# A change to a kernel

A Trainium2 kernel in raw Bass. Each change is traced through the code before it is run; then its result is given, and at the end why.

## The inputs

From the reference program:

~~~python
D_MODEL = 1024
BATCH = 1
SEQ = 256
DEPTH = 2
DEC_BATCH = 8
DEC_SEQ = 16
PAST_LEN = 128
CHUNK = 64
H_A = 4
DH_A = 64
H_B = 4
DK_B = 64
DV_B = 128
GATE_RANK = 16
GATE_TAU = 16.0
GLA_BLOCK = 64
H_C = 4
DH_C = 64
H_IDX = 4
D_IDX = 64
TOPK_MAX = 256
D_FF = 2816
SB_BLOCK = 128
DSA_BLOCK = 64
MACARON_W = 0.5
EPS = 1e-6
MIX_WIDTH = H_A * DH_A + H_B * DV_B + H_C * DH_C
IN_COLS = (H_A * DH_A, H_A * DH_A, H_A * DH_A,
           H_B * DK_B, H_B * DK_B, H_B * DV_B, H_B * DV_B, GATE_RANK,
           H_C * DH_C, DH_C, DH_C, H_IDX * D_IDX, D_IDX, H_IDX)
D_IN = sum(IN_COLS)
SPLIT_POINTS = tuple(int(v) for v in np.cumsum(IN_COLS)[:-1])
kernel_name = 'hybrid_stream_encoder_step'
_drawn_inputs = setup_inputs
def setup_inputs(seed: int = 0) -> dict:
    key = jax.random.key(seed)
    ks = jax.random.split(key, 24)
    nrm = lambda k, shape, s: jax.random.normal(k, shape, jnp.float32) * s
    return {
        'x_prompt': nrm(ks[0], (BATCH, SEQ, D_MODEL), 1.0),
        'x_sample': nrm(ks[1], (DEC_BATCH, DEC_SEQ, D_MODEL), 1.0),
        'cache_k_sb': nrm(ks[2], (DEPTH, DEC_BATCH, PAST_LEN, H_A, DH_A), 1.0),
        'cache_v_sb': nrm(ks[3], (DEPTH, DEC_BATCH, PAST_LEN, H_A, DH_A), 1.0),
        'cache_k_dsa': nrm(ks[4], (DEPTH, DEC_BATCH, PAST_LEN, DH_C), 1.0),
        'cache_v_dsa': nrm(ks[5], (DEPTH, DEC_BATCH, PAST_LEN, DH_C), 1.0),
        'cache_k_idx': nrm(ks[6], (DEPTH, DEC_BATCH, PAST_LEN, D_IDX), 1.0),
        'state_gla': nrm(ks[7], (DEPTH, DEC_BATCH, H_B, DK_B, DV_B), 0.5),
        'c_prompt': nrm(ks[8], (BATCH, D_MODEL), 1.0),
        'c_sample': nrm(ks[9], (DEC_BATCH, D_MODEL), 1.0),
        'w_ada': nrm(ks[10], (DEPTH, D_MODEL, 9 * D_MODEL), 0.5 * D_MODEL ** -0.5),
        'b_ada': nrm(ks[11], (DEPTH, 9 * D_MODEL), 0.01),
        'norm_gains': 1.0 + nrm(ks[12], (DEPTH, 6, D_MODEL), 0.05),
        'w_ffn1_in': nrm(ks[13], (DEPTH, D_MODEL, 2 * D_FF), D_MODEL ** -0.5),
        'w_ffn1_out': nrm(ks[14], (DEPTH, D_FF, D_MODEL), D_FF ** -0.5),
        'w_ffn2_in': nrm(ks[15], (DEPTH, D_MODEL, 2 * D_FF), D_MODEL ** -0.5),
        'w_ffn2_out': nrm(ks[16], (DEPTH, D_FF, D_MODEL), D_FF ** -0.5),
        'w_in': nrm(ks[17], (DEPTH, D_MODEL, D_IN), D_MODEL ** -0.5),
        'w_gla_gate': nrm(ks[18], (DEPTH, GATE_RANK, H_B * DK_B), GATE_RANK ** -0.5),
        'b_gla_gate': nrm(ks[19], (DEPTH, H_B * DK_B), 0.1),
        'gla_norm': 1.0 + nrm(ks[20], (DEPTH, H_B * DV_B), 0.05),
        'w_out': nrm(ks[21], (DEPTH, MIX_WIDTH, D_MODEL), MIX_WIDTH ** -0.5),
    }
def setup_inputs(seed=0):
    import zlib
    import numpy as np
    out = dict(_drawn_inputs(seed))
    spreads = {}
    factors = {}
    for name, (base, spread) in spreads.items():
        noise = np.random.default_rng([zlib.crc32(name.encode()), seed]).standard_normal(out[name].shape)
        drawn = base * np.exp(spread * noise) if base else spread * noise
        out[name] = __import__('jax').numpy.asarray(drawn.astype(out[name].dtype))
    for name, factor in factors.items():
        out[name] = (out[name] * factor).astype(out[name].dtype)
    return out
~~~

## The kernel

This version passes the check below. Parts that the changes do not touch are left out, as marked.

~~~python
from contextlib import ExitStack
import concourse.bass as bass
from concourse import mybir
ALU = mybir.AluOpType
ACT = mybir.ActivationFunctionType
F32 = mybir.dt.float32
F32R = mybir.dt.float32r
AX = mybir.AxisListType.X
P = 128
EPS = 1e-6
MACARON_W = 0.5
GATE_TAU = 16.0
# ... lines 13 to 18 left out
        self.sem = ctx.enter_context(nc.semaphore(name))
        self.per_layer, self.step, self.start, self.before = per_layer, step, start, before
    def credit(self, engine):
        engine.sem_inc(self.sem, self.start)
    def at(self, layer, n):
        return layer * (self.per_layer * self.step) + (n * self.step + (self.start + self.before * self.step))
def encoder_program(nc, T):
    x_prompt, x_sample = T["x_prompt"], T["x_sample"]
    _, SEQ, D = x_prompt.shape
    B, S, _ = x_sample.shape
    DEPTH, _, PAST, HA, DH = T["cache_k_sb"].shape
    HB, DK, DV = T["state_gla"].shape[2:]
# ... lines 31 to 37 left out
    NP, NS = SEQ, B * S
    N = NP + NS
    TT = N // P
    KD = D // P
    KF = FF // P
    CH = 64
    LP = 32
    NBP = NP // LP
    NK = PAST + 2 * S
    PAIRS = B // 2
# ... lines 48 to 52 left out
    NU = 24
# ... lines 54 to 58 left out
    TM_W = 128 * len(TM_TILES)
    U_F1IN, U_F1OUT = 0, KF
    U_WIN = U_F1OUT + KF // 2
    U_WOUT = U_WIN + NU // 2
    U_F2IN = U_WOUT + KD // 2
    U_F2OUT = U_F2IN + KF
    UNITS = U_F2OUT + KF // 2
    assert UNITS % 2 == 0
    WOUT_CHUNKS = (6, 0, 2, 4)
    TILES = (2, 0, 1)
# ... lines 69 to 71 left out
    ADA_BANK, ADA_BANK_B = 6, 7
# ... lines 73 to 97 left out
    with ExitStack() as ctx:
# ... lines 99 to 110 left out
        act_hi = place("act_hi", [P, KD, N], F32R)
        act_lo = place("act_lo", [P, KD, N], F32R)
# ... lines 113 to 128 left out
        ones_v = place("ones_v", [P, P])
# ... lines 130 to 139 left out
        ones_row = place("ones_row", [P, 256])
        mixing_at = cursor[0]
        rstd = place("rstd", [P, N])
        sq = place("sq", [P, 2, N])
        sumsq = place("sumsq", [P, N])
        scaled = place("scaled", [P, N])
# ... lines 146 to 152 left out
        def overlay(offset):
            at = [arena + offset]
            def put(name, shape, dt=F32):
                size = 4
                for n in shape[1:]:
                    size *= n
                t = nc.alloc_sbuf_tensor_at(name, shape, dt, offset=at[0])
                at[0] += (size + 31) // 32 * 32
                assert at[0] <= nc.sbuf_usable_end, (name, at[0] - nc.sbuf_usable_end)
                return t
            return put
        put = overlay(0)
# ... lines 165 to 170 left out
        put = overlay(KF * N * 4 * 2 + 3 * D * 4)
        square_out = put("square_out", [P, D])
        put = overlay(KF * N * 4)
        y = put("y", [P, KD, NP])
        put = overlay(0)
# ... lines 176 to 179 left out
        put = overlay(KF * N * 4)
# ... lines 181 to 185 left out
        put = overlay(0)
# ... lines 187 to 190 left out
        phase = NU * N * 4 + TT * TM_W * 4 + 2 * N * 4
        tile_at = lambda u: u * N * 4
        k_sb_raw = nc.alloc_sbuf_tensor_at("k_sb_raw", [P, B, 2 * P], F32, offset=stage_at)
        kc_raw = nc.alloc_sbuf_tensor_at("kc_raw", [P, B, 2, DH], F32, offset=stage_at + 8192)
        ki_raw = nc.alloc_sbuf_tensor_at("ki_raw", [P, B, 2, DH], F32, offset=stage_at + 12288)
        assert stage_end - stage_at == 16384
        put = overlay(phase)
        kcT = put("kcT", [P, B, P])
        kiT = put("kiT", [P, B, P])
        vc_past = put("vc_past", [P, B, 2, DH])
        qc_bd = put("qc_bd", [P, 2, B, 32])
        qi_bd = put("qi_bd", [P, 2, B, 32])
        vc_new = put("vc_new", [P, 2, DH])
        score_at = [phase + 4096 * 3 + 2048 * 2 + 512]
# ... lines 205 to 209 left out
        put = overlay(dsa_at)
        relu_p = put("relu_p", [P, 2, N])
        relu_s = put("relu_s", [P, PAIRS, NK])
        w_sel = scaled[:, 0:P]
        put = overlay(score_at[0])
# ... lines 215 to 219 left out
        gstate = nc.alloc_sbuf_tensor_at("gstate", [P, B, 2, DV], F32, offset=stage_at)
        put = overlay(phase)
        kaT = put("kaT", [P, 2, B, P])
        va_past = put("va_past", [P, B, 2 * P])
        put("apart", [P, 2, B, 32])
        rest = put("rest", [P, HA, N + 2])
        rest_s = put("rest_s", [P, PAIRS, NK + 1])
        last_std = put("last_std", [P, N])
# ... lines 228 to 233 stand in the diff
        sample_rows = keep_s[:].rearrange("p i k -> p (i k)")[:, 0:PAIRS * P]
        put = overlay(tile_at(VB))
        keep = put("keep", [P, HA, N])
        put = overlay(tile_at(QA))
        gla_out = put("gla_out", [P, HB, N])
        assert U_WOUT % 2 == 1
# ... lines 240 to 246 stand in the diff
        q_in = U[:, QI:QI + 2, :]
        q_dec = U[:, QB:QB + 4, :].rearrange("p (c e) n -> p c e n", e=2)
        decay = cumdecay
        put = overlay(tile_at(QC))
        states = put("states", [P, NBP, 2, DV])
        ps = ctx.enter_context(nc.psum_tensor("ps", [P, 8, 512], F32))
        def sig(name, per_layer, step=1, start=0, before=0):
            return Signal(ctx, nc, name, per_layer, step, start, before)
        sem = lambda name: ctx.enter_context(nc.semaphore(name))
# ... lines 256 to 269 left out
        hi_ready = sig("hi_ready", UNITS)
        lo_ready = sig("lo_ready", UNITS, start=2)
        unit_used = sig("unit_used", UNITS, start=2)
# ... lines 273 to 348 left out
        att_read = sig("att_read", 2)
        past_turned = sig("past_turned", 1)
        sample_rows_mm = sig("sample_rows_mm", 1)
        sample_rows_ready = sig("sample_rows_ready", 1)
        pv_mm = sig("pv_mm", 6)
        mix_hi = sig("mix_hi", 3)
        mix_lo = sig("mix_lo", 3)
# ... lines 356 to 367 left out
        att_mm = sig("att_mm", 2)
        att_ready = sig("att_ready", 2)
        kv_mm = sig("kv_mm", 2)
# ... lines 371 to 378 stand in the diff
        gla_hi = sig("gla_hi", HB)
        gla_lo = sig("gla_lo", HB)
        rows_stored = sig("rows_stored", 10, 16)
# ... lines 382 to 387 left out
            c, e = h // 2, h % 2
            return ps[:, 4 + 2 * c, e * NP:(e + 1) * NP], ps[:, 5 + 2 * c, e * NS:(e + 1) * NS]
        def sample_logits(i):
# ... lines 391 to 396 stand in the diff
        TM_BANK = (2, 3, 0, 2, 3, 0)
        def half_columns(slot):
            return w_ada_slot[slot][:].rearrange("p a n -> p (a n)").rearrange("p (k n) -> p k n", n=512)
        def per_seq(component):
            return mod[:, component, :, 1:NSEQ].unsqueeze(3).broadcast_to([P, KD, B, S])
        def wait_y(engine, l, nth, k):
            if k < TT - 1:
                engine.wait_ge(y_done.sem, y_done.at(l, nth * (TT - 1) + k + 1))
            else:
                engine.wait_ge(unit_used.sem, unit_used.at(l, (U_WIN, U_F2IN, UNITS)[nth]))
# ... lines 407 to 420 left out
        def _(sp):
# ... lines 422 to 442 left out
            for l in range(DEPTH):
# ... lines 444 to 488 left out
                for u, chunk in enumerate(WOUT_CHUNKS):
                    slot = (U_WOUT + u) % 2
                    slot_free(U_WOUT + u)
                    for half in range(2):
                        row = (chunk + half) * P
                        sp.dma_start(w_raw[slot][:, half * 1024:(half + 1) * 1024],
                                     T["w_out"][l, row:row + P, :]).then_inc(raw_landed[slot].sem, 16)
# ... lines 496 to 507 left out
        def _(pool):
# ... lines 509 to 552 left out
            for l in range(DEPTH):
# ... lines 554 to 586 left out
                def ada_gap(n, layer, components, u0):
# ... lines 588 to 591 left out
                    for k, units in ((3, 3), (4, 6), (5, 8), (6, 8)):
                        pool.wait_ge(unit_used.sem, unit_used.at(l, u0 + units))
# ... lines 594 to 629 left out
                pool.tensor_tensor(k_out, k_out, k, ALU.mult).then_inc(k_out_ready.sem, 1)
                pool.tensor_tensor(k_in[:], k_in[:], k, ALU.mult)
                pool.tensor_tensor(q_in, q_in, q, ALU.mult).then_inc(qk_ready.sem, 1)
# ... lines 633 to 660 left out
                pool.wait_ge(states_ready.sem, states_ready.at(l, NBP))
                pass_gate()
                for c in range(2):
                    pool.dma_start(T["new_gla_p"][l, 0, 2 * c:2 * c + 2].rearrange("h k v -> (h k) v"),
                                   states[:, NBP - 1, c, :]).then_inc(states_stored.sem, 16)
                for h in range(HB):
# ... lines 667 to 669 left out
                    pool.wait_ge(gla_copied.sem, gla_copied.at(l, h + 1))
                    pool.tensor_tensor(gla_out[:, h, :], gla_out[:, h, :], U[:, RB + h, :], ALU.mult).then_inc(gla_gated.sem, 1)
                pool.wait_ge(states_ready.sem, states_ready.at(l, NBP + 1))
# ... lines 673 to 678 left out
                pool.wait_ge(gla_gated.sem, gla_gated.at(l, HB))
                pool.wait_ge(gla_mm.sem, gla_mm.at(l, HB))
                pool.wait_ge(rows_stored.sem, rows_stored.at(l, 10))
                pool.wait_ge(states_stored.sem, states_stored.at(l, 4))
                pool.wait_ge(unit_used.sem, unit_used.at(l, U_WOUT + 2))
# ... lines 684 to 691 left out
        def _(act):
# ... lines 693 to 698 left out
            eps_col = small[:, 0:1]
            def sum_x(k):
                act.activation(square_out[:], x[:, TILES[k], :], ACT.Square, scale=float(D) ** -0.5, accum_out=st(k, X_SUM))
                act.drain()
                act.activation(st(k, X_STD), st(k, X_SUM), ACT.Sqrt, bias=eps_col).then_inc(x_std.sem, 1)
# ... lines 704 to 707 left out
            def ada_pair(n):
# ... lines 709 to 711 left out
                act.activation(ada_rows_b[:], ps[:, ADA_BANK_B, 0:256], ACT.Copy).then_inc(ada_rows_ready, 1)
# ... lines 713 to 721 left out
            for l in range(DEPTH):
                def split_hi(u, slot):
                    act.wait_ge(raw_landed[slot].sem, raw_landed[slot].at(l, 0) + (u // 2 + 1) * 32)
                    act.wait_ge(unit_used.sem, unit_used.at(l, 0) + (u - 1))
                    act.activation(w_hi[slot][:], w_raw[slot][:], ACT.Copy).then_inc(hi_ready.sem, 1)
                def split_first_hi(u, units_done):
                    act.wait_ge(raw_landed[u % 2].sem, raw_landed[u % 2].at(l, 0) + (u // 2 + 1) * 32)
                    act.wait_ge(unit_used.sem, unit_used.at(l, units_done))
                    act.activation(first_hi[:], w_raw[u % 2][:], ACT.Copy).then_inc(hi_ready.sem, 1)
                def split_hi_in_loop(j, u):
                    slot = u % 2
                    act.wait_ge(raw_landed[slot].sem, raw_landed[slot].at(l, 0) + (j * 16 + (u // 2 + 1) * 32))
                    act.wait_ge(unit_used.sem, unit_used.at(l, 0) + (j + (u - 1)))
                    act.activation(w_hi[slot][:], w_raw[slot][:], ACT.Copy).then_inc(hi_ready.sem, 1)
                def modulate(nth):
                    folded = ((FOLD_HEAD, FOLD_F2)[l], FOLD_F1[l], FOLD_GAP1[l])[nth]
                    act.wait_ge(gain_folded, folded)
                    for f in range(KD):
# ... lines 740 to 749 left out
                        act.activation(y[:, f, :], prompt_chunk(f), ACT.Identity, scale=scale, bias=shift).then_inc(y_ready.sem, 1)
# ... lines 751 to 754 left out
                def square_y_right(nth, k):
# ... lines 756 to 760 left out
                    act.activation(st(k, Y_STD), st(k, RIGHT_SUM), ACT.Sqrt, bias=st(k, LEFT_MEAN)).then_inc(y_std.sem, 1)
# ... lines 762 to 765 left out
                def square_x_right(nth, k):
# ... lines 767 to 771 left out
                    act.activation(st(k, X_STD), st(k, X_SUM), ACT.Sqrt, bias=st(k, X_LEFT_MEAN)).then_inc(x_std.sem, 1)
# ... lines 773 to 791 left out
                def hidden(u0, h0, j, s, copy_ada=None):
# ... lines 793 to 795 left out
                    act.wait_ge(unit_used.sem, unit_used.at(l, u0 + s + 1) + j)
                    act.wait_ge(hidden_ready.sem, hidden_ready.at(l, h0 + s - 1) + j)
# ... lines 798 to 825 left out
                def w_in_unit(n, meanwhile=None):
# ... lines 827 to 829 left out
                    act.wait_ge(unit_used.sem, unit_used.at(l, U_WIN + n + 1))
                    act.activation(U[:, WIN_TILES[n], :], ps[:, win_bank(n), 0:N], ACT.Copy).then_inc(u_even.sem, 1)
                def softplus():
# ... lines 833 to 838 left out
                    act.activation(cumdecay[:], cumdecay[:], ACT.Ln, bias=1.0).then_inc(softplus_ready.sem, 1)
# ... lines 840 to 861 left out
                def exponentials():
                    act.wait_ge(neg_max_ready.sem, neg_max_ready.at(l, 1))
                    for h in range(HA):
                        for t, cols in enumerate((slice(0, P), slice(P, N))):
                            ins = act.activation(dsa_w[:, h, cols], dsa_w[:, h, cols], ACT.Exp, scale=QSCALE,
                                                 bias=small[:, 8 + 4 * t + h:9 + 4 * t + h],
# ... lines 868 to 870 left out
                    for i in range(PAIRS):
                        ins = act.activation(dsa_sw[:, i, :], sample_logits(i), ACT.Exp, scale=QSCALE,
                                             bias=small[:, 16 + i:17 + i], accum_out=small[:, 32 + i:33 + i])
# ... lines 874 to 898 left out
                def copy_sample_values_and_rows():
                    act.wait_ge(pv_mm.sem, pv_mm.at(l, 3))
                    for h in range(2):
                        rows = slice(64 * h, 64 * h + 64)
# ... lines 903 to 910 left out
                def mix_prompts(c):
                    act.wait_ge(pv_mm.sem, pv_mm.at(l, 3 + c + 1))
                    act.activation(act_hi[:, c, 0:NP], ps[:, SB_PV_BANK + c, 0:NP], ACT.Copy).then_inc(mix_hi.sem, 1)
                def mix_samples():
                    act.wait_ge(pv_mm.sem, pv_mm.at(l, 6))
                    for h in range(2):
                        rows = slice(64 * h, 64 * h + 64)
                        ins = act.activation(act_hi[rows, 0:2, NP:N].rearrange("p c (b t) -> p c b t", t=S),
# ... lines 919 to 940 left out
                act.activation(act_hi[:, 6:8, :], dsa_out[:], ACT.Copy).then_inc(dsa_hi.sem, 1)
                for h in range(HA):
                    act.wait_ge(z_mm.sem, z_mm.at(l, 5 + h + 1))
# ... lines 944 to 954 stand in the diff
                def square_and_scale(h):
                    act.wait_ge(gla_mm.sem, gla_mm.at(l, h + 1))
                    prompt, sample = gla_banks(h)
                    act.activation(gla_sqs[h][:, 0:NP], prompt, ACT.Square)
                    act.activation(gla_sqs[h][:, NP:N], sample, ACT.Square).then_inc(gla_sq.sem, 1)
                    gain = params_t[:, 120 + h:121 + h]
                    act.activation(gla_out[:, h, 0:NP], prompt, ACT.Identity, scale=gain)
                    act.activation(gla_out[:, h, NP:N], sample, ACT.Identity, scale=gain).then_inc(gla_copied.sem, 1)
# ... lines 963 to 969 left out
                square_and_scale(3)
                mix_prompts(0)
                mix_prompts(1)
# ... lines 973 to 987 stand in the diff
                    act.wait_ge(gate_tr.sem, gate_tr.at(l, 2 + n + 1))
                    if n == 0:
                        act.wait_ge(gate_spread.sem, gate_spread.at(l, 2))
                    act.activation(gate_tok[:, n, :], ps[:, 6:8, :].rearrange("p a n -> p (a n)"), ACT.Copy).then_inc(gate_read.sem, 1)
                    if n == 0:
                        split_first_hi(U_F2IN, U_WOUT + 1)
# ... lines 994 to 1012 left out
        def _(dve):
# ... lines 1014 to 1022 left out
            def norm_x(k):
                dve.reciprocal(st(k, X_RSTD), st(k, X_STD))
                dve.drain()
                dve.tensor_scalar(own_tok[TILES[k]], x[:, TILES[k], :], st(k, X_RSTD), None, ALU.mult).then_inc(x_normed.sem, 1)
# ... lines 1027 to 1029 left out
            def ada(n, component, bias_at, bank=ADA_BANK_B):
                dve.wait_ge(ada_tr, n + 1)
                dst = mod[:, bass.ds(component, 1), :, :].rearrange("p a (q j) s -> p (a q) j s", j=2)
                bias = params_t[:, bass.ds(bias_at, 8)].rearrange("p (q j) -> p q j", j=2)
# ... lines 1034 to 1067 left out
            for l in range(DEPTH):
                def split_lo(g, slot):
                    dve.wait_ge(hi_ready.sem, hi_ready.at(l, 1) + g)
                    dve.tensor_tensor(w_lo[slot][:], w_raw[slot][:], w_hi[slot][:].bitcast(F32), ALU.subtract).then_inc(lo_ready.sem, 1)
# ... lines 1072 to 1134 left out
                def add_y(nth, k):
# ... lines 1136 to 1139 left out
                    for ready, cols in ((x_left_ready, slice(0, 512)), (x_ready, slice(512, 1024))):
                        dve.scalar_tensor_tensor(out=x[:, tile, cols], in0=own_tok[tile][:, cols], scalar=st(k, Y_RSTD),
                                                 in1=x[:, tile, cols], op0=ALU.mult, op1=ALU.add).then_inc(ready.sem, 1)
# ... lines 1143 to 1153 left out
                def normalise(k, normed, cols):
                    tile = TILES[k]
                    dve.tensor_scalar(own_tok[tile][:, cols], x[:, tile, cols], st(k, X_RSTD), None, ALU.mult).then_inc(normed.sem, 1)
# ... lines 1157 to 1187 left out
                def hidden(u0, h0, j, s):
                    split_lo(j + (u0 + s + 1), (u0 + s + 1) % 2)
                    dve.wait_ge(silu_ready.sem, silu_ready.at(l, h0 + s + 1) + j)
# ... lines 1191 to 1267 left out
                def w_in_unit(n, meanwhile=None):
# ... lines 1269 to 1271 left out
                    dve.wait_ge(unit_used.sem, unit_used.at(l, U_WIN + n + 1))
# ... lines 1273 to 1280 left out
                def mix_low_prompts(c):
                    dve.wait_ge(mix_hi.sem, mix_hi.at(l, c + 1))
                    dve.tensor_tensor(act_lo[:, c, 0:NP], ps[:, SB_PV_BANK + c, 0:NP], act_hi[:, c, 0:NP].bitcast(F32),
                                      ALU.subtract).then_inc(mix_lo.sem, 1)
                def mix_low_samples():
                    dve.wait_ge(mix_hi.sem, mix_hi.at(l, 3))
                    for h in range(2):
                        rows = slice(64 * h, 64 * h + 64)
                        v = lambda t: t[rows, 0:2, NP:N].rearrange("p c (b t) -> p c b t", t=S)
                        ins = dve.tensor_tensor(v(act_lo), sample_view(rows, h, SB_SAMPLE_BANK), v(act_hi).bitcast(F32), ALU.subtract)
                    ins.then_inc(mix_lo.sem, 1)
# ... lines 1292 to 1350 left out
                def select_own_weights():
                    prompt_rounds(5)
                    dve.wait_ge(wsel_mm.sem, wsel_mm.at(l, 1))
                    dve.tensor_tensor(w_sel[:].rearrange("p (i k) -> p i k", k=32), ps[:, 6, 0:P].rearrange("p (i k) -> p i k", k=32),
                                      own_step[:].unsqueeze(1).broadcast_to([P, PAIRS, 32]), ALU.mult).then_inc(wsel_ready.sem, 1)
# ... lines 1356 to 1361 left out
                def prompt_logits():
# ... lines 1363 to 1370 left out
                    dve.tensor_scalar(small[:, 8:16], small[:, 8:16], -QSCALE, None, ALU.mult).then_inc(neg_max_ready.sem, 1)
# ... lines 1372 to 1375 left out
                def prompt_weights():
# ... lines 1377 to 1379 left out
                    dve.tensor_scalar(small[:, 16:20], small[:, 16:20], -QSCALE, None, ALU.mult).then_inc(neg_max_ready.sem, 1)
# ... lines 1381 to 1389 left out
                def sample_weights():
# ... lines 1391 to 1393 left out
                    dve.tensor_tensor(dsa_sw[:], dsa_sw[:], small[:, 32:36].unsqueeze(2).broadcast_to([P, PAIRS, NK]),
                                      ALU.mult).then_inc(weights_ready.sem, 1)
# ... lines 1396 to 1421 left out
                dve.tensor_scalar(off[:], left[:], TAKEN_BELOW, LOGIT_OFF, ALU.is_gt, ALU.mult).then_inc(off_ready.sem, 1)
# ... lines 1423 to 1430 left out
                for kind in range(2):
                    dve.wait_ge(att_mm.sem, att_mm.at(l, kind + 1))
                    for e in range(2):
                        for t in ((0, 1), (2,))[kind]:
                            ins = dve.tensor_tensor(att_v[:, t, :, e, :],
                                                    ps[:, 4 + 2 * kind + e, t % 2 * 256:t % 2 * 256 + 256].rearrange("p (c n) -> p c n", n=P),
                                                    gla_mask[:, kind, :].unsqueeze(1).broadcast_to([P, 2, P]), ALU.mult)
                    ins.then_inc(att_ready.sem, 1)
                dve.wait_ge(kv_mm.sem, kv_mm.at(l, 1))
                for n in range(NBP):
                    for c in range(2):
# ... lines 1442 to 1444 left out
                        else:
                            end = LP * n + LP - 1
                            ins = dve.scalar_tensor_tensor(out=states[:, n, c, :], in0=states[:, n - 1, c, :],
                                                           scalar=decay[:, c, end:end + 1], in1=kv, op0=ALU.mult, op1=ALU.add)
                    ins.then_inc(states_ready.sem, 1)
# ... lines 1450 to 1453 left out
                for h in range(HA):
# ... lines 1455 to 1458 left out
                    for a, b, at in ((0, P, 0), (P, N, P + 1)):
                        dve.tensor_tensor_scan(rest[:, h, at:at + b - a][:, ::-1], keep[:, h, a:b][:, ::-1], ones_row[:, 0:b - a],
                                               1.0, ALU.mult, ALU.mult)
# ... lines 1462 to 1467 left out
                dve.drain()
                for i in range(PAIRS):
# ... lines 1470 to 1479 stand in the diff
                                      ALU.subtract).then_inc(gla_lo.sem, 1)
                dve.wait_ge(dsa_hi.sem, dsa_hi.at(l, 1))
# ... lines 1482 to 1491 stand in the diff
                        end = NP + S * b + S - 1
                        ins = dve.scalar_tensor_tensor(out=gstate_new[:, b, c, :], in0=gstate[:, b, c, :],
                                                       scalar=decay[:, c, end:end + 1],
# ... lines 1495 to 1506 stand in the diff
                dve.wait_ge(rows_stored.sem, rows_stored.at(l, 10))
                dve.wait_ge(states_stored.sem, states_stored.at(l, 4))
                spread_gate(1)
                split_lo(U_WOUT + 3, (U_WOUT + 3) % 2)
# ... lines 1511 to 1538 left out
        def _(pe):
            for never_zero in (unit_used, params_tr, kt_tr, gate_mm):
# ... lines 1541 to 1578 left out
            def ada_quarters(n, quarters, bank=ADA_BANK):
                for q in quarters:
                    ada_quarter(n, q, 16 * ada_loads(4 * n + q), ADA_SLOT[n][q], bank)
# ... lines 1582 to 1604 left out
            pe.transpose(ps[:, ADA_BANK_B, 0:P], ada_rows[:, 0:P], ident[:]).then_inc(left_tr, 1)
            shift_rows(2)
            def right_shift(f):
                if f == 1:
                    shift_rows(3)
                if f == 2:
                    pe.wait_ge(ada_rows_ready, 2)
                    pe.wait_ge(left_mod_ready, 1)
                    pe.transpose(ps[:, ADA_BANK_B, 0:P], ada_rows[:, P:2 * P], ident[:]).then_inc(ada_tr, 1)
            for l in range(DEPTH):
# ... lines 1615 to 1632 left out
                def hidden(u0, h0, norm, j, s, first=False, between=None):
                    split_ready(j + (u0 + s))
                    pe.wait_ge(hidden_ready.sem, hidden_ready.at(l, h0 + s - 1) + j)
                    hi, lo = (first_hi, first_lo) if first else (w_hi[(u0 + s) % 2], w_lo[(u0 + s) % 2])
                    column_tiles(IN_BANK[s % 2], hi, lo, (0, 1024), P, norm, between=between).then_inc(unit_used.sem, 1)
# ... lines 1638 to 1650 left out
                def tile_products(slot, tile, src_hi, src_lo, chunk, kc, first, last):
                    tok = slice(tile * P, (tile + 1) * P)
                    a, al = src_hi[:, chunk, tok], src_lo[:, chunk, tok]
                    cols = [slice(kc * 1024 + half * 512, kc * 1024 + half * 512 + 512) for half in range(2)]
                    for half in range(2):
                        pe.matmul(y_half(tile, half), a, w_hi[slot][:, cols[half]], start=first, stop=False)
                    for half in range(2):
                        pe.matmul(y_half(tile, half), al, w_hi[slot][:, cols[half]], start=False, stop=False)
                    for half in range(2):
                        m = pe.matmul(y_half(tile, half), a, w_lo[slot][:, cols[half]], start=False, stop=last)
                    return m
                def gates_to_tokens(nth, n):
                    if n == 0:
                        folded = ((FOLD_F1[0], FOLD_GAP3)[l], FOLD_F1[l], FOLD_GAP2[l])[nth]
                        pe.wait_ge(gain_folded, folded)
                    else:
                        pe.wait_ge(gate_read.sem, gate_read.at(l, 2 * nth + 1))
                        pe.wait_ge(gate_spread.sem, gate_spread.at(l, nth + 1))
                    for f in range(KD):
                        rows = mod[:, 3 * nth + 2, f, 0:1].broadcast_to([P, P]) if n == 0 else spare_tok[:, f * P:(f + 1) * P]
                        m = pe.transpose(ps[:, 6 + f // 4, (f % 4) * P:(f % 4 + 1) * P], rows, ident[:])
                    m.then_inc(gate_tr.sem, 1)
                def last_two(u, chunks, src_hi, src_lo, nth, ready, turn_gates=None):
                    def products(n, k):
                        for kc in range(2):
                            m = tile_products((u + n) % 2, TILES[k], src_hi, src_lo, chunks[n] + kc, kc, False, False)
                        return m
                    def last_products(k, halves=range(2)):
                        tok, slot = slice(TILES[k] * P, (TILES[k] + 1) * P), (u + 1) % 2
                        for half in halves:
                            out = y_half(TILES[k], half)
                            for kc in range(2):
                                a, al = src_hi[:, chunks[1] + kc, tok], src_lo[:, chunks[1] + kc, tok]
                                cols = slice(kc * 1024 + half * 512, kc * 1024 + half * 512 + 512)
                                pe.matmul(out, a, w_hi[slot][:, cols], start=False, stop=False)
                                pe.matmul(out, a, w_lo[slot][:, cols], start=False, stop=False)
                                m = pe.matmul(out, al, w_hi[slot][:, cols], start=False, stop=(kc == 1))
# ... lines 1688 to 1699 left out
                    products(0, 2).then_inc(unit_used.sem, 1)
                    last_products(1).then_inc(y_done.sem, 1)
                    if nth == 2 and l == LAST:
                        last_products(2).then_inc(unit_used.sem, 1)
# ... lines 1704 to 1708 left out
                    transpose_samples(banks, range(4))
                    pe.wait_ge(x_normed.sem, x_normed.at(l, TT * nth + 1))
                    transpose_samples(banks, range(4, KD)).then_inc(sample_tr.sem, 1)
# ... lines 1712 to 1717 stand in the diff
                    transpose_prompts(0, range(4, KD))
                    pe.wait_ge(x_left_normed.sem, x_left_normed.at(l, TT * nth + 3))
                    for g in range(4):
                        if g == 2:
# ... lines 1722 to 1728 stand in the diff
                        pe.wait_ge(hidden_ready.sem, hidden_ready.at(l, h0 + KF - 2 + n))
                        for kc in range(2):
                            m = tile_products(u0 % 2, tile, hid_hi, hid_lo, kc, kc, kc == 0, False)
                    m.then_inc(unit_used.sem, 1)
                    gates_to_tokens(nth, 0)
                    for u in range(1, units - 2):
                        split_ready(u0 + u)
                        for kc in range(2):
                            for tile in TILES:
                                m = tile_products((u0 + u) % 2, tile, hid_hi, hid_lo, 2 * u + kc, kc, False, False)
                        m.then_inc(unit_used.sem, 1)
                    gates_to_tokens(nth, 1)
# ... lines 1741 to 1769 left out
                def w_in_unit(n, midway=None):
# ... lines 1771 to 1777 left out
                    column_tiles(win_bank(n), hi, lo, (0, P), 256, 1, midway).then_inc(unit_used.sem, 1)
# ... lines 1779 to 1949 left out
                def key_values(banks, tile, halves):
                    for half in range(2):
                        for c in range(2):
                            for e in range(2):
                                for g in range(4):
                                    rows = slice(32 * g, 32 * g + 32)
                                    at = (half * 2 + c) * P
                                    m = pe.matmul(ps[64 * e:64 * e + 64, banks + g, at:at + P],
                                                  k_rows[rows, halves + half, P * c + 64 * e:P * c + 64 * e + 64],
                                                  TM[rows, tile(half), TM_VB + (2 * c + e) * P:TM_VB + (2 * c + e + 1) * P], start=True, stop=True)
                    m.then_inc(kv_mm.sem, 1)
# ... lines 1961 to 1963 left out
                key_values(0, lambda half: half, 0)
# ... lines 1965 to 1975 left out
                for c in range(2):
# ... lines 1977 to 1984 left out
                    for b in range(B):
                        out = ps[:, 5 + 2 * c, 0:2 * NS].rearrange("p (e n) -> p e n", e=2)[:, :, S * b:S * b + S]
                        m = pe.matmul(out, gstate[:, b, c, :], q_dec[:, c, :, NP + S * b:NP + S * b + S],
                                      start=False, stop=(b == B - 1), skip_group_check=True)
                    m.then_inc(att_read.sem, 1)
                pe.wait_ge(states_ready.sem, states_ready.at(l, NBP))
# ... lines 1991 to 1993 left out
                def add_states(c):
                    for n in range(1, NBP):
                        out = ps[:, 4 + 2 * c, :].rearrange("p (e n) -> p e n", e=2)[:, :, LP * n:LP * n + LP]
                        m = pe.matmul(out, states[:, n - 1, c, :], q_dec[:, c, :, LP * n:LP * n + LP],
                                      start=False, stop=(n == NBP - 1), skip_group_check=True)
                    m.then_inc(gla_mm.sem, 2)
# ... lines 2000 to 2008 stand in the diff
                    for i in range(PAIRS):
                        for b2 in range(2):
                            for c in range(2):
                                at = 64 * b2 + 32 * c
                                m = pe.matmul(ps[at:at + 32, 0, i * P:(i + 1) * P], sb_swT[:, i, at:at + 32],
                                              va_past[:, 2 * i + b2, P * c:P * c + P], start=True, stop=True)
                    m.then_inc(sample_rows_mm.sem, 1)
                def new_values_and_turn():
                    pe.wait_ge(wt_ready.sem, wt_ready.at(l, 5))
                    for c in range(2):
                        new_w = snT.rearrange("p i (b2 r) -> p (i b2) r", b2=2)[:, :, 32 * c:32 * c + 32]
                        out = ps[:, SB_SAMPLE_BANK, :].rearrange("p (b r) -> p b r", b=B)[:, :, 32 * c:32 * c + 32]
                        pe.matmul(out, TM[:, 2, TM_VA + P * c:TM_VA + P * c + P], new_w, start=(c == 0), stop=False,
                                  skip_group_check=True)
                    pe.wait_ge(sample_rows_ready.sem, sample_rows_ready.at(l, 1))
                    for i in range(PAIRS):
                        m = pe.matmul(ps[:, SB_SAMPLE_BANK, i * P:(i + 1) * P], sample_rows[:, i * P:(i + 1) * P], ident[:],
                                      start=False, stop=(i == PAIRS - 1), skip_group_check=True)
                    m.then_inc(pv_mm.sem, 1)
# ... lines 2028 to 2030 left out
                add_states(1)
                pe.wait_ge(keep_ready.sem, keep_ready.at(l, 5))
# ... lines 2033 to 2068 stand in the diff
                if l < LAST:
                    for g in range(len(LOOP_F2)):
                        four_hidden(U_F2IN, KF, 2, 4 * g, lambda qs: ada_quarters(N_F2 + g, qs), N_F2 + g,
# ... lines 2072 to 2110 left out
~~~

## The check

Each version is built for the chip and then run in the instruction-level simulator with its race detector on. The run must end, and the outputs must be finite and agree with the reference within bounds. A version can fail by a data race, a semaphore race, a deadlock, NaN or inf, wrong values, a read of memory that it has not written, or a refusal by the build. The simulator fills memory that was never written with NaN and refuses most reads of bytes that still belong to an earlier tile. The race detector takes semaphore waits and drains, with what follows from them, as order. Queue order serves between TensorE's matmuls and transposes, except in the row-tile case below; on another engine it does not order a compute instruction's write after an earlier compute instruction's read, whatever the distance. It also counts as data races, when nothing orders them, two engines on one PSUM bank and 32-partition quadrant, reads included; two matmuls from different row tiles of one tiling mode into one bank and quadrant; and two Pool instructions in which different Q7 cores both read or both write the same 16 partitions, the cores being counted from each operand's start partition. A wait on an engine's compute instruction covers its earlier compute instructions. Most reads of SBUF or PSUM bytes last written under another tensor's name are refused, padding included.

## Change 1, to the kernel above

~~~diff
--- before.py
+++ after.py
@@ -228,6 +228,7 @@
         put = overlay(phase)
         sb_wT = put("sb_wT", [P, HA, N])
         sb_swT = put("sb_swT", [P, PAIRS, P])
+        put = overlay(phase + (2 * B * P + B * 2 * P + 2 * B * 32) * 4)
         gstate_new = put("gstate_new", [P, B, 2, DV])
         put = overlay(tile_at(VA))
         keep_s = put("keep_s", [P, PAIRS, NK])
@@ -240,7 +241,6 @@
         att = nc.alloc_sbuf_tensor_at("att", [P, TT, HB * P], F32, offset=w_split_at[0])
         first_sqs = nc.alloc_sbuf_tensor_at("first_sqs", [P, 2, N], F32, offset=w_split_at[1])
         gla_sqs = [first_sqs[:, 0, :], first_sqs[:, 1, :], kc_dup[:], ki_dup[:]]
-        gla_stds = [rstd[:], sumsq[:], scaled[:], last_std[:]]
         put = overlay(phase - 2 * N * 4)
         k_in = put("k_in", [P, 2, N])
         k_out = U[:, QC:QC + 2, :]
@@ -371,8 +371,10 @@
         states_ready = sig("states_ready", NBP + 1)
         gla_mm = sig("gla_mm", HB)
         gla_sq = sig("gla_sq", HB)
-        gla_mean_mm = sig("gla_mean_mm", HB)
-        gla_std = sig("gla_std", HB)
+        gla_mean_mm = sig("gla_mean_mm", 1)
+        gla_std = sig("gla_std", 1)
+        gla_inverse = sig("gla_inverse", 1)
+        gla_spread = sig("gla_spread", HB)
         gla_copied = sig("gla_copied", HB)
         gla_gated = sig("gla_gated", HB)
         gla_f32 = sig("gla_f32", HB)
@@ -391,6 +393,7 @@
             return ps[:, 4 + i, 0:NK]
         SAMPLE_BANKS, SAMPLE_BANKS_F2 = (4, 5), (4, 7)
         DSA_PV_BANK, SB_PV_BANK = 5, 2
+        GLA_STD_BANK = 6
         DSA_SAMPLE_BANK, SB_SAMPLE_BANK = 4, 1
         SB_TURN_BANK = (2, 3, 0, 1)
         KA_BANK = (2, 3, 0, 1)
@@ -944,11 +947,11 @@
                     act.activation(keep[:, h, :], ps[:, 4 + h, 0:N], ACT.Sigmoid, scale=-QSCALE).then_inc(keep_ready.sem, 1)
                 act.wait_ge(u_odd.sem, u_odd.at(l, NU // 2))
                 act.activation(U[:, RB:RB + 4, :], U[:, RB:RB + 4, :], ACT.Silu).then_inc(silu_r_ready.sem, 1)
-                act.wait_ge(att_read.sem, att_read.at(l, 2))
-                split_hi(U_WOUT + 1, (U_WOUT + 1) % 2)
                 act.wait_ge(z_mm.sem, z_mm.at(l, 10))
                 act.activation(keep_s[:, 0:3, :], ps[:, 0, 0:3 * NK].rearrange("p (i k) -> p i k", k=NK), ACT.Sigmoid, scale=-QSCALE)
                 act.activation(keep_s[:, 3, :], ps[:, 1, 0:NK], ACT.Sigmoid, scale=-QSCALE).then_inc(keep_ready.sem, 1)
+                act.wait_ge(att_read.sem, att_read.at(l, 2))
+                split_hi(U_WOUT + 1, (U_WOUT + 1) % 2)
                 def copy_turned(h):
                     act.wait_ge(wt_tr.sem, wt_tr.at(l, h + 1))
                     act.activation(sb_wT[:, h, :], ps[:, SB_TURN_BANK[h], 0:N], ACT.Copy).then_inc(wt_ready.sem, 1)
@@ -973,15 +976,13 @@
                 act.wait_ge(wt_tr.sem, wt_tr.at(l, 5))
                 act.activation(sb_swT[:], ps[:, 0, :].rearrange("p (i r) -> p i r", r=P), ACT.Copy).then_inc(past_turned.sem, 1)
                 new_weights(1, wt_ready)
-                for h in range(HB):
-                    act.wait_ge(gla_mean_mm.sem, gla_mean_mm.at(l, h + 1))
-                    act.activation(gla_stds[h], ps[:, 4 + h, 0:N], ACT.Sqrt, bias=eps_col).then_inc(gla_std.sem, 1)
                 mix_samples()
+                act.wait_ge(gla_mean_mm.sem, gla_mean_mm.at(l, 1))
+                act.activation(last_std[:], ps[:, GLA_STD_BANK, 0:N], ACT.Sqrt, bias=eps_col).then_inc(gla_std.sem, 1)
+                split_hi(U_WOUT + 2, (U_WOUT + 2) % 2)
                 for h in range(HB):
                     act.wait_ge(gla_f32.sem, gla_f32.at(l, h + 1))
                     act.activation(act_hi[:, 2 + h, :], gla_out[:, h, :], ACT.Copy).then_inc(gla_hi.sem, 1)
-                    if h == 1:
-                        split_hi(U_WOUT + 2, (U_WOUT + 2) % 2)
                 split_hi(U_WOUT + 3, (U_WOUT + 3) % 2)
                 act.wait_ge(gla_lo.sem, gla_lo.at(l, HB))
                 for n in range(2):
@@ -1470,10 +1471,6 @@
                     dve.tensor_tensor_scan(rest_s[:, i, 0:NK][:, ::-1], keep_s[:, i, :][:, ::-1], ones_row[:, 0:NK], 1.0, ALU.mult, ALU.mult)
                 dve.drain()
                 dve.tensor_tensor(keep_s[:], rest_s[:, :, 1:NK + 1], rest_s[:, :, 0:NK], ALU.subtract).then_inc(weights_ready.sem, 1)
-                def invert_gla_std(h):
-                    dve.wait_ge(gla_std.sem, gla_std.at(l, h + 1))
-                    dve.reciprocal(gla_stds[h], gla_stds[h])
-                    dve.drain()
                 def gla_low(h):
                     dve.wait_ge(gla_hi.sem, gla_hi.at(l, h + 1))
                     dve.tensor_tensor(act_lo[:, 2 + h, :], gla_out[:, h, :], act_hi[:, 2 + h, :].bitcast(F32),
@@ -1482,10 +1479,7 @@
                 dve.tensor_tensor(act_lo[:, 6:8, :], dsa_out[:], act_hi[:, 6:8, :].bitcast(F32), ALU.subtract).then_inc(dsa_lo.sem, 1)
                 mix_low_prompts(0)
                 mix_low_prompts(1)
-                split_lo(U_WOUT + 1, (U_WOUT + 1) % 2)
-                dve.wait_ge(sample_rows_mm.sem, sample_rows_mm.at(l, 1))
-                dve.tensor_copy(sample_rows, ps[:, 0, :]).then_inc(sample_rows_ready.sem, 1)
-                mix_low_samples()
+                dve.drain()
                 dve.wait_ge(kv_mm.sem, kv_mm.at(l, 2))
                 for b in range(B):
                     for c in range(2):
@@ -1495,12 +1489,19 @@
                                                        in1=ps[:, 4 + b // 2, (b % 2 * 2 + c) * P:(b % 2 * 2 + c + 1) * P],
                                                        op0=ALU.mult, op1=ALU.add)
                 ins.then_inc(states_ready.sem, 1)
+                dve.wait_ge(sample_rows_mm.sem, sample_rows_mm.at(l, 1))
+                dve.tensor_copy(sample_rows, ps[:, 0, :]).then_inc(sample_rows_ready.sem, 1)
+                mix_low_samples()
+                dve.wait_ge(gla_mean_mm.sem, gla_mean_mm.at(l, 1))
+                split_lo(U_WOUT + 1, (U_WOUT + 1) % 2)
+                dve.wait_ge(gla_std.sem, gla_std.at(l, 1))
+                dve.reciprocal(last_std[:], last_std[:]).then_inc(gla_inverse.sem, 1)
                 for h in range(HB):
-                    invert_gla_std(h)
                     if h == 2:
                         split_lo(U_WOUT + 2, (U_WOUT + 2) % 2)
                     dve.wait_ge(gla_gated.sem, gla_gated.at(l, h + 1))
-                    dve.tensor_tensor(gla_out[:, h, :], gla_out[:, h, :], gla_stds[h], ALU.mult).then_inc(gla_f32.sem, 1)
+                    dve.wait_ge(gla_spread.sem, gla_spread.at(l, h + 1))
+                    dve.tensor_tensor(gla_out[:, h, :], gla_out[:, h, :], ps[:, 6 + h % 2, 0:N], ALU.mult).then_inc(gla_f32.sem, 1)
                     if h >= 1:
                         gla_low(h - 1)
                 gla_low(HB - 1)
@@ -1712,6 +1713,8 @@
                     last_products(2, (1,)).then_inc(unit_used.sem, 1)
                     n = (N_GAP1[l], N_GAP2[l], N_GAP3)[nth]
                     ada_quarters(n, range(4))
+                    if nth != 1:
+                        ada_quarters(n + 1, (0,), ADA_BANK_B)
                     pe.wait_ge(x_left_normed.sem, x_left_normed.at(l, TT * nth + 2))
                     transpose_prompts(0, range(4))
                     pe.wait_ge(x_normed.sem, x_normed.at(l, TT * nth + 2))
@@ -1722,7 +1725,7 @@
                             pe.wait_ge(x_normed.sem, x_normed.at(l, TT * nth + 3))
                         transpose_prompts(1, (2 * g, 2 * g + 1)).then_inc(prompt_tr.sem, 1)
                     if nth != 1:
-                        ada_quarters(n + 1, range(4), ADA_BANK_B)
+                        ada_quarters(n + 1, range(1, 4), ADA_BANK_B)
                 def proj_out(u0, units, h0, nth):
                     split_ready(u0)
                     for n, tile in enumerate((1, 2, 0)):
@@ -2000,9 +2003,16 @@
                 def sb_prompt_values(c):
                     pe.wait_ge(wt_ready.sem, wt_ready.at(l, 2 * c + 2))
                     prompt_values(sb_wT, SB_PV_BANK, c, lambda t, h: TM[:, t, TM_VA + 64 * h:TM_VA + 64 * h + 64])
-                def gla_mean(h):
-                    pe.wait_ge(gla_copied.sem, gla_copied.at(l, h // 2 * 2 + 2))
-                    pe.matmul(ps[:, 4 + h, 0:N], ones_v[:], gla_sqs[h], start=True, stop=True).then_inc(gla_mean_mm.sem, 1)
+                def gla_means():
+                    for h in range(HB):
+                        rows = slice(32 * h, 32 * h + 32)
+                        m = pe.matmul(ps[rows, GLA_STD_BANK, 0:N], ones_v[:, rows], gla_sqs[h], start=True, stop=True)
+                    m.then_inc(gla_mean_mm.sem, 1)
+                def spread_inverse(h0):
+                    for h in range(h0, h0 + 2):
+                        row = slice(32 * h, 32 * h + 1)
+                        pe.matmul(ps[:, 6 + h % 2, 0:N], ones_row[row, 0:P], last_std[row, :], start=True, stop=True
+                                  ).then_inc(gla_spread.sem, 1)
                 def past_value_rows():
                     pe.wait_ge(past_turned.sem, past_turned.at(l, 1))
                     pe.wait_ge(v_cache_landed[1].sem, v_cache_landed[1].at(l, 1))
@@ -2033,36 +2043,41 @@
                 turn_weights(2)
                 sb_prompt_values(0)
                 turn_weights(3)
-                gla_mean(0)
-                gla_mean(1)
                 sb_prompt_values(1)
-                gla_mean(2)
+                pe.wait_ge(gla_copied.sem, gla_copied.at(l, HB))
+                key_values(4, lambda half: 2, 2)
                 pe.wait_ge(weights_ready.sem, weights_ready.at(l, 10))
                 for i in range(PAIRS):
                     pe.transpose(ps[:, 0, i * P:(i + 1) * P], keep_s[:, i, 0:PAST], ident[:])
                 turn_new_weights(keep_s, 1, wt_tr)
-                gla_mean(3)
-                past_value_rows()
-                new_values_and_turn()
-                pe.wait_ge(gla_std.sem, gla_std.at(l, HB))
-                key_values(4, lambda half: 2, 2)
+                def dsa_part(tile):
+                    for kc in range(2):
+                        m = tile_products(U_WOUT % 2, tile, act_hi, act_lo, WOUT_CHUNKS[0] + kc, kc, kc == 0, False)
+                    return m
                 split_ready(U_WOUT)
                 pe.wait_ge(dsa_lo.sem, dsa_lo.at(l, 1))
                 pe.wait_ge(mix_lo.sem, mix_lo.at(l, 2))
-                for tile in (0, 1, 2):
-                    if tile == 1:
-                        pe.wait_ge(mix_lo.sem, mix_lo.at(l, 3))
-                    if tile == 2:
-                        pe.wait_ge(states_ready.sem, states_ready.at(l, NBP + 1))
-                    for kc in range(2):
-                        m = tile_products(U_WOUT % 2, tile, act_hi, act_lo, WOUT_CHUNKS[0] + kc, kc, kc == 0, False)
-                m.then_inc(unit_used.sem, 1)
-                gates_to_tokens(1, 0)
+                dsa_part(0)
+                past_value_rows()
+                new_values_and_turn()
+                pe.wait_ge(states_ready.sem, states_ready.at(l, NBP + 1))
+                gla_means()
+                dsa_part(2)
+                pe.wait_ge(mix_lo.sem, mix_lo.at(l, 3))
+                dsa_part(1).then_inc(unit_used.sem, 1)
                 split_ready(U_WOUT + 1)
                 for kc in range(2):
                     for tile in TILES:
                         m = tile_products((U_WOUT + 1) % 2, tile, act_hi, act_lo, WOUT_CHUNKS[1] + kc, kc, False, False)
+                        if kc == 0 and tile == TILES[1]:
+                            pe.wait_ge(gla_inverse.sem, gla_inverse.at(l, 1))
+                            spread_inverse(0)
+                        if kc == 1 and tile == TILES[0]:
+                            pe.wait_ge(gla_f32.sem, gla_f32.at(l, 2))
+                            spread_inverse(2)
                 m.then_inc(unit_used.sem, 1)
+                pe.wait_ge(gla_f32.sem, gla_f32.at(l, HB))
+                gates_to_tokens(1, 0)
                 def gla_ready(n):
                     pe.wait_ge(gla_lo.sem, gla_lo.at(l, WOUT_CHUNKS[2 + n]))
                 last_two(U_WOUT + 2, WOUT_CHUNKS[2:4], act_hi, act_lo, 1, gla_ready, lambda: gates_to_tokens(1, 1))
~~~

### Trace

1. Diff in order.
- `gstate_new` gets a new SBUF place.
- `gla_stds` goes.
- `gla_mean_mm` and `gla_std` become one per layer, and `gla_inverse` (1) and `gla_spread` (HB) are new.
- `GLA_STD_BANK = 6`.
- ACT: sample sigmoids move before `split_hi(U_WOUT + 1)`; one Sqrt replaces four; `split_hi(U_WOUT + 2)` moves up.
- DVE: `invert_gla_std` goes, a drain is added, gstate_new is computed before the sample rows copy, `split_lo(U_WOUT + 1)` moves later, and the multiply reads PSUM banks 6 and 7.
- PE: quarter 0 of `n + 1` moves up in bank 7; `gla_means` and `spread_inverse` replace `gla_mean`; `key_values(4, ...)`, the dsa products and `gates_to_tokens(1, 0)` are reordered.

2. Placement of gstate_new. `kaT` is 2·8·128·4 = 8192 bytes, `va_past` 8192, `apart` 2048. The new offset is phase + (2048+2048+512)·4 = phase + 18432, exactly where `rest` starts. `rest` is 4·386·4 = 6176 bytes, and `rest_s` 4·161·4 = 2576, padded to 2592, so `last_std` starts 8768 bytes further on. gstate_new is 8·2·128·4 = 8192 bytes and stops short of it. It covers `rest` and part of `rest_s`, and no longer touches `va_past`, so computing it before `past_value_rows` does not disturb that read.

3. Does anything still read `rest` or `rest_s`? The last printed reader is the DVE subtraction that raises `weights_ready` to 10. The writer is also DVE, and queue order would not do. The added `dve.drain()` stands after that read and before the gstate_new loop. The next layer's scans rewrite the region only after its store: DVE passes `states_stored.at(l, 4)` late in this layer. The columns `rest[..., P]`, `rest[..., N+1]` and `rest_s[..., NK]` are set in lines left out. Whether they are set per layer is not printed. The score buffers start at phase + 16896 and run upward through the same area each layer, which points to per-layer setting.

4. Banks 4 to 7 for `key_values(4, ...)`. These held GLA outputs. PE now waits `gla_copied.at(l, HB)` first, which covers both ACT squares and scaled copies. Row group g writes bank 4+g alone, so different row tiles do not share a bank. DVE reads all four banks after `kv_mm` 2 and raises `states_ready` to NBP+1, and PE waits for that before `gla_means` and `dsa_part(2)`.

5. `gla_means`. For h = 0..3 the output is rows 32h..32h+31 of bank 6, with all 128 input partitions and 32 columns of `ones_v`. The four use the same row tile and distinct quadrants. The Trainium skill's PSUM page puts a start's clearing at bank and written quadrant, so one head's start leaves the others. All 128 partitions are written before ACT reads them. Head h's mean is in every row of its quadrant. ACT waits `gla_mean_mm` 1, which is put on the last matmul and covers the earlier ones.

6. Lifetime of the squares. Heads 0 and 1 use `first_sqs` at `w_split_at[1]`. Could the split of U_WOUT+1 overwrite them? `split_hi` waits `att_read` 2, which fits `att` at `w_split_at[0]`. The low half formerly followed `mix_low_prompts(1)`, which implied the first two means. It now follows an explicit DVE wait on `gla_mean_mm`. The exact table of `w_split_at` is left out; the move agrees with the low half being the overlaid one. Heads 2 and 3 stay in `kc_dup` and `ki_dup`, with no printed writer in between.

7. `last_std`. ACT writes all of it, DVE inverts it in place after `gla_std` 1, and PE reads it after `gla_inverse` 1. The K=1 operands start at partitions 0, 32, 64 and 96, all permitted row positions, and both sides share the partition. `ones_row` is [P, 256], already read as ones on all partitions by the scans. The output is 128×384 fp32, 1536 bytes, inside one bank.

8. Row tiles in the spread banks. h=0 at row 0 and h=2 at row 64 both write bank 6; h=1 and h=3 both write bank 7. Do these collide? `spread_inverse(2)` follows `gla_f32` 2, which follows DVE's reads after `gla_spread` 1 and 2, so the earlier writes and reads are complete. While PE writes h=1 in bank 7, DVE reads bank 6. For h=0, ACT's Sqrt read of bank 6 precedes `gla_inverse`. Afterwards `gates_to_tokens(1, 0)` rewrites both banks, behind `gla_f32.at(l, HB)`. The DVE multiply has one PSUM input, which is legal, and reads columns 0..383, all written.

9. y banks. `y_half` is left out. In the passing order tile 0 required only mix_lo 2 (banks 2, 3), tile 1 mix_lo 3 (bank 1), tile 2 states_ready (banks 4 upward). That supports tile 0 in 2 and 3, tile 1 in 0 and 1, tile 2 in 4 and 5. Then `dsa_part(0)` may precede `past_value_rows` (bank 0) and `new_values_and_turn` (bank 1), and `dsa_part(1)` comes last, behind mix_lo 3, which also follows DVE's copy of bank 0. Each tile still has its `kc == 0` start once, and `unit_used` still rises on the last.

10. Is there a wait cycle? PE up to `dsa_part(0)` needs dsa_lo and mix_lo 2, which need only earlier PE products. DVE then takes kv_mm 2, already issued, before the sample rows. PE's `past_value_rows` supplies `sample_rows_mm`; DVE replies; pv_mm 6 lets ACT run `mix_samples`; mix_hi 3 frees DVE. PE reaches `gla_means`; ACT takes the Sqrt and waits in `split_hi(U_WOUT + 2)` for the unit_used that `dsa_part(1)` raises. PE needs only mix_lo 3, already coming. DVE splits U_WOUT+1, inverts, and PE passes `gla_inverse` after tile 0 of kc 0.

11. Middle trips of that unit. At kc 1, tile 2, PE waits `gla_f32` 2. DVE does heads 0 and 1 with spreads 1 and 2, and raises 2 before `gla_low(0)`. At h=2 it splits U_WOUT+2, whose high half needs only the finished U_WOUT. Head 3 needs `gla_spread` 4, issued at once after the wait. PE's `gla_f32` 4 then arrives; DVE's intervening `gla_low` calls need ACT's gla_hi 1 and 2, which ACT gives after f32 1 and 2. `m` is reassigned by every tile product, so unit_used marks the last one. No cycle.

12. Sample sigmoids moved up. They wait `z_mm` 10, an earlier PE result that does not depend on the U_WOUT+1 split; keep_s keeps its name. The order of `hi_ready` increments is unchanged. The sample rows copy overwrites keep_s after `sample_rows_mm`, behind the PE transposes.

13. Early ada quarter. It follows quarters 0..3 of n, so load order is kept. Load k=4 needs unit 6 of the projection, already done. Bank 7 was last read with bank 6 by the one gate copy instruction, so whatever frees bank 6 for n frees bank 7. The printed transposes between show no use of bank 7; for nth != 1 the samples use 4 and 5. The inner waits of `ada_quarter` are left out.

14. Weighing. The riskiest new access is the gstate_new write over `rest`, closed by the drain and by `states_stored.at(l, 4)`. Next is the reuse of bank 6 by different row tiles, closed by `pe.wait_ge(gla_f32.sem, gla_f32.at(l, 2))`. The residue is the unseen boundary columns and `y_half`. No fault follows from the printed lines, so the forecast is a pass.

Verdict before the run: it passes the check (chance of passing: 84 in 100).

### Result

The version passed the check. It also gave the right result on a Trainium2 chip.

## Why change 1 passed

A near version failed with a data race:

~~~text
RaceCondition: Single-core race (core 0)
WRITE(w_lo0_56) without proper synchronization with prior op READ(first_sqs_142) which is PE instruction #2845, but this WRITE is only synchronized with PE instructions through #2832.
Prior Instruction I-7400 :  PE Matmult out=[dt.float32@ps_set+3072:[[4096, 32], [1, 384]]] in=[dt.float32@first_sqs_142_set:[[768, 128], [1, 384]], dt.float32@ones_v_67_set:[[128, 128], [1, 32]]] start_tensor_calc=True stop_tensor_calc=True tile_size=(128, 32) tile_position=(0, 0) 
[cut]
~~~

From that version to this one:

~~~diff
--- before.py
+++ after.py
@@ -1493,4 +1493,5 @@
                 dve.tensor_copy(sample_rows, ps[:, 0, :]).then_inc(sample_rows_ready.sem, 1)
                 mix_low_samples()
+                dve.wait_ge(gla_mean_mm.sem, gla_mean_mm.at(l, 1))
                 split_lo(U_WOUT + 1, (U_WOUT + 1) % 2)
                 dve.wait_ge(gla_std.sem, gla_std.at(l, 1))
@@ -2061,6 +2062,6 @@
                 new_values_and_turn()
                 pe.wait_ge(states_ready.sem, states_ready.at(l, NBP + 1))
+                gla_means()
                 dsa_part(2)
-                gla_means()
                 pe.wait_ge(mix_lo.sem, mix_lo.at(l, 3))
                 dsa_part(1).then_inc(unit_used.sem, 1)
~~~

The easiest break was the reuse of the squares' memory. `first_sqs` lies at `w_split_at[1]`, and `gla_sqs` puts heads 0 and 1 there. `U_WOUT` is odd, so `split_lo(U_WOUT + 1, (U_WOUT + 1) % 2)` writes slot 0's low half.

The old order had an implied guard: `gla_mean(0)` and `gla_mean(1)` stood before `sb_prompt_values(1)` on PE, and DVE reached the split only after `mix_low_prompts(1)`. This change moves all four means behind `states_ready.at(l, NBP + 1)`, so that guard is gone. `mix_low_samples()` follows only pv_mm 6, which PE raises before the means. The closing line is `dve.wait_ge(gla_mean_mm.sem, gla_mean_mm.at(l, 1))`, directly before the split.

The near version lacks that line and issues `gla_means()` after `dsa_part(2)`. Its message names WRITE(w_lo0) against READ(first_sqs) by a PE matmul at PSUM element 3072, which is 6 · 512, bank 6, with tile_position (0, 0): head 0's mean. The write was ordered with PE only through #2832, and the read is #2845. The rule, from the check's text and the message, is that a write over an overlaid buffer needs a wait or an explicit drain covering its last reader. The added wait supplies it. Whether moving `gla_means()` alone would cure it was not run; the printed code shows no other DVE wait before the split that would cover the means.

The trace in hindsight. The forecast was right. Step 6 decided it: it found the explicit DVE wait on `gla_mean_mm` that replaces the order once implied by `mix_low_prompts(1)`. Recounted: 8192 + 8192 + 2048 = 18432 bytes for the offset, 6176 + 2592 = 8768 to `last_std`, above the 8192 of `gstate_new`.

Step 6 inferred the overlay from a left-out `w_split_at`; the near message confirms w_lo0 over `first_sqs`. Step 3 rested on unseen boundary columns, step 9 on an inferred `y_half`, step 13 on left-out waits in `ada_quarter`. The pass settles these for the simulator, and the chip's result was right too. Step 14 ranked the `gstate_new` overlay and bank 6 as riskiest, ahead of the place where the near version failed.

To carry over. When a change moves the last reads of an overlaid buffer later on one engine, check that the engine which next writes those bytes under another name waits on a semaphore raised after those reads, because a wait on some other result may have covered them only through the old issue order.
